# A change to a kernel

A Trainium2 kernel in raw Bass. Each change is traced through the code before it is run; then its result is given, and at the end why.

## The inputs

From the reference program:

~~~python
D_MODEL = 1024
BATCH = 1
SEQ = 512
DEPTH = 1
HEAD_DIM = 64
D_MIX = D_MODEL
A_HEADS = D_MIX // 2 // HEAD_DIM
A_KV = A_HEADS // 4
B_HEADS = D_MIX // 2 // HEAD_DIM
B_KV = B_HEADS // 4
D_A = A_HEADS * HEAD_DIM
D_B = B_HEADS * HEAD_DIM
KV_A = A_KV * HEAD_DIM
KV_B = B_KV * HEAD_DIM
N_HEADS_TOTAL = A_HEADS + B_HEADS
SWA_WINDOW = 128
ATTN_BLOCK = 128
CMP_LEN = 32
CMP_STRIDE = 16
CMP_HIDDEN = 256
SEL_LEN = 64
SEL_TOPK = 16
NSA_WINDOW = 512
NSA_Q_CHUNK = 32
N_NSA_BRANCHES = 3
N_BUCKETS = 32
MAX_DISTANCE = 128
FORCE_BONUS = 1e4
EPS = 1e-6
PROJ_SIZES = (D_A, KV_A, KV_A, D_A,
              D_B, KV_B, KV_B, KV_B, KV_B, KV_B, KV_B, D_B, B_HEADS * N_NSA_BRANCHES)
D_PROJ = sum(PROJ_SIZES)
CONV_WIDTH = D_MODEL
CONV_K = 3
RET_HEADS = 4
RET_QK_DIM = D_MODEL // RET_HEADS
RET_V_DIM = 2 * RET_QK_DIM
RET_QK = RET_HEADS * RET_QK_DIM
RET_V = RET_HEADS * RET_V_DIM
CHUNK = 128
ROPE_BASE = 10000.0
D_FF = -(-8 * D_MODEL // (3 * 256)) * 256
def setup_inputs(seed=0):
    out = dict(first_inputs(seed))
    for name, value in second_inputs(seed + 1).items():
        if name != "x":
            out[name + "_2"] = value
    return out
def setup_inputs(seed=0):
    import zlib
    import numpy as np
    out = dict(_drawn_inputs(seed))
    spreads = {}
    factors = {'b_ada': 8.0,
     'norm_gain': 3.95,
     'b_nsa_gate': 8.0,
     'q_gain_a': 8.0,
     'k_gain_a': 8.0,
     'sinks': 32.564,
     'q_gain_b': 8.0,
     'k_gain_cmp': 8.0,
     'k_gain_sel': 8.0,
     'k_gain_win': 8.0,
     'cmp_pos_k': 8.0,
     'w_cmp_k1': 3.727,
     'w_cmp_k2': 3.877,
     'rel_bias': 2.795,
     'g_ret_2': 14.527,
     'g_ffn_2': 5.334}
    for name, (base, spread) in spreads.items():
        noise = np.random.default_rng([zlib.crc32(name.encode()), seed]).standard_normal(out[name].shape)
        drawn = base * np.exp(spread * noise) if base else spread * noise
        out[name] = __import__('jax').numpy.asarray(drawn.astype(out[name].dtype))
    for name, factor in factors.items():
        out[name] = (out[name] * factor).astype(out[name].dtype)
    return out
~~~

## The kernel

This version passes the check below. Parts that the changes do not touch are left out, as marked.

~~~python
from contextlib import ExitStack
import numpy as np
import concourse.bass as bass
from concourse import mybir
F32 = mybir.dt.float32
F32R = mybir.dt.float32r
ACT = mybir.ActivationFunctionType
ALU = mybir.AluOpType
AX = mybir.AxisListType.X
P = 128
S = 512
NI = S // P
D = 1024
KT = D // P
SLOTS = 4
AHEAD = 2
HD = 64
# ... lines 18 to 22 left out
RET_HEADS = 4
STRIP = S + (NI - 1) * P
D_FF = 2816
FT = D_FF // P
KC, VC, KA, VA, KS, VS, KW, VW, QA, QB, ZA, ZB = 0, 1, 2, 3, 4, 5, 6, 7, 8, 12, 16, 20
IN_COLS = [1792, 1920, 512, 640, 2048, 2176, 2304, 2432]
Q_COLS = [0, 1280]
Z_COLS = [768, 2560]
GB_COL = 3072
GA_COL, GR_COL = 9216, 10240
# ... lines 33 to 39 stand in the diff
_, O_Z, O_GB, O_WO, O_CONV, O_YA, O_QKV, O_GATE, O_YR, O_O, O_FF, O_DOWN = (
    sum(PHASE_OUTS[:n]) for n in range(len(PHASE_OUTS)))
N_OUTS = sum(PHASE_OUTS)
U_PAIRED = 18
NORM_TILES = [QA, QA + 1, QA + 2, QA + 3, QB, QB + 1, QB + 2, QB + 3, KA, KS, KW]
NORM_GAINS = [0, 0, 0, 0, 1, 1, 1, 1, 2, 4, 5]
NORM_GROUPS = [(0, 4), (4, 8), (8, 11)]
# ... lines 47 to 54 stand in the diff
class Step:
    def __init__(self, s):
        self.group, n = divmod(s, 8)
        self.i, self.branch = divmod(self.group, 3)
        self.j, self.g = divmod(n, 2)
        self.head = 4 * self.g + self.j
# ... lines 61 to 70 left out
class Own:
    def __init__(self, eng, sem):
        self.eng, self.sem, self.base, self.n, self.it, self.per = eng, sem, 0, 0, None, 0
# ... lines 74 to 77 left out
    def wait(self):
        v = self.base + self.n
        self.eng.wait_ge(self.sem, v if self.it is None else self.it * self.per + v)
    def begin(self, it, per, first=0):
        self.base += self.n
        self.n, self.it, self.per = 0, it, per
        self.base -= first * per
        self.first = first
    def end(self, count):
        assert self.n == self.per, (self.n, self.per)
        self.base += self.first * self.per + count * self.per
        self.n, self.it = 0, None
def at(it, per, base):
    return base if it is None else it * per + base
def hybrid_block(nc, x, c, w_ada, b_ada, norm_gain, w_in, b_nsa_gate, q_gain_a, k_gain_a, sinks,
# ... lines 93 to 98 left out
    with ExitStack() as stack:
        KB = 1024
        BASE = 16512
        def sb(name, shape, kb, dt=F32):
            return nc.alloc_sbuf_tensor_at(name, shape, dt, offset=BASE + int(kb * KB))
        def sem(name):
            return stack.enter_context(nc.semaphore(name))
        raw = sb("w_raw", [P, SLOTS, KT, P], 0)
        whi = sb("w_hi", [P, SLOTS, KT, P], 16, F32R)
        wlo = sb("w_lo", [P, SLOTS, KT, P], 32, F32R)
# ... lines 109 to 114 left out
        col = const("columns", [P, N_VEC])
# ... lines 116 to 129 left out
        msq = const("mean_squares", [P, NI])
        rstd = const("rstd", [P, NI])
# ... lines 132 to 146 left out
        lg = const("log_decay", [P, 8])
# ... lines 148 to 156 left out
        R = 60
# ... lines 158 to 191 left out
        g_hi = sb("g_hi", [P, KT, S], R, F32R)
        g_lo = sb("g_lo", [P, KT, S], R + 16, F32R)
# ... lines 194 to 198 left out
        tt = sb("temps", [P, 5, S], R + 88)
        a_hi = sb("a_hi", [P, KT, S], R + 99, F32R)
        a_lo = sb("a_lo", [P, KT, S], R + 115, F32R)
        ret = sb("ret", [P, 16, S], R + 48)
        ret_hi = sb("ret_hi", [P, 16, S], R + 48, F32R)
        ret_lo = sb("ret_lo", [P, 16, S], R + 99, F32R)
# ... lines 205 to 211 stand in the diff
        k_hi = sb("k_hi", [P, 2, S], R + 107, F32R)
        k_lo = sb("k_lo", [P, 2, S], R + 111, F32R)
        v_hi = sb("v_hi", [P, NI, S], R + 115, F32R)
# ... lines 215 to 221 stand in the diff
        head_sum = sb("head_sum", [P, S], R + 88)
        head_sq = sb("head_sq", [P, 2, S], R + 90)
        head_ssq = sb("head_ssq", [P, S], R + 94)
        val = sb("ret_val", [P, S], R + 96)
        val2 = sb("ret_val2", [P, S], 56)
        val3 = sb("ret_val3", [P, S], 58)
        sig_r = sb("sigmoid_r", [P, KT, S], R + 131)
# ... lines 229 to 241 left out
        ps = nc.alloc_psum_tensor("ps", [P, 8, S], F32)
        raw_in = [sem(f"raw_in{s}") for s in range(SLOTS)]
        raw_in2 = [sem(f"raw_in2_{s}") for s in range(SLOTS)]
        hi_done, lo_done = sem("hi_done"), sem("lo_done")
        unit_done = sem("unit_done")
        evac = sem("evac")
# ... lines 248 to 264 left out
        def pe_unit(pe, it, per, u, per_o, o, mov_hi, mov_lo, kts=KT, k0=0, first=True, last=True,
                    hi_sem=None, lo_sem=None, base=0):
            slot, bank = u % SLOTS, ps[:, o % 4]
            pe.wait_ge(hi_done, at(it, per, u + 1))
            pe.wait_ge(lo_done, at(it, per, u + 1))
            if first and o >= 4:
                pe.wait_ge(evac, at(it, per_o, o - 3))
            passes = ((whi, mov_hi, hi_sem), (wlo, mov_hi, None), (whi, mov_lo, lo_sem))
            for n, (w, mov, ready) in enumerate(passes):
                for k in range(kts):
                    if ready is not None:
                        pe.wait_ge(ready, base + k0 + k + 1)
                    mm = pe.matmul(bank, w[:, slot, k], mov[:, k0 + k],
                                   start=first and n == 0 and k == 0,
                                   stop=last and n == 2 and k == kts - 1)
            mm.then_inc(unit_done, 1)
        def act_convert(act, it, per, u, kts=KT):
            slot = u % SLOTS
            act.wait_ge(raw_in[slot], at(it, 4 * per, 16 * (u // SLOTS + 1)))
            if u < U_PAIRED:
                act.wait_ge(raw_in2[slot], at(it, 4 * per, 16 * (u // SLOTS + 1)))
            if u >= SLOTS:
                act.wait_ge(unit_done, at(it, per, u - 3))
            act.activation(whi[:, slot, 0:kts], raw[:, slot, 0:kts], ACT.Copy).then_inc(hi_done, 1)
        def dve_convert(dve, it, per, u, kts=KT):
            slot = u % SLOTS
            dve.wait_ge(hi_done, at(it, per, u + 1))
            nc.vector.tensor_tensor(wlo[:, slot, 0:kts], raw[:, slot, 0:kts], whi[:, slot, 0:kts].bitcast(F32),
                                    ALU.subtract).then_inc(lo_done, 1)
        def act_out(act, it, per, u, dst, o, func, scale=1.0):
            count = at(it, per, u + 1)
            apart(act, it)
            act.wait_ge(unit_done, count)
            act.activation(dst, ps[:, o % 4], func, scale=scale).then_inc(evac, 1)
# ... lines 299 to 304 stand in the diff
            return t[:, bass.ds(it * per + n, 1)].rearrange("p a n -> p (a n)")
        def col_of(t, it, per, n):
            return t[:, n:n + 1] if it is None else t[:, bass.ds(it * per + n, 1)]
        w_in_v = w_in[0].rearrange("(k p) n -> p k n", p=P)
        w_out_v = w_out[0].rearrange("(k p) n -> p k n", p=P)
        w_in2_v = w_in_2[0].rearrange("(k p) n -> p k n", p=P)
# ... lines 311 to 319 left out
        def _(sp):
            for first, src in ((V_C, c), (V_ADA, b_ada), (V_NORM, norm_gain)):
                n = src.shape[1] // P
                sp.dma_start(vec[first:first + n, :], src.rearrange("a (m p) -> (a m) p", p=P)).then_inc(m["vec_in"], 16)
            sp.dma_start(x_tok[:], x[0].rearrange("(i p) d -> p i d", p=P)).then_inc(m["x_in"], 16)
            for k in range(KT):
                sp.dma_start(ada[:, k], w_ada_v[:, k, 0:2048]).then_inc(ada_in[k // 2], 16)
            def load(it, per, u, src, kts=KT):
                slot = u % SLOTS
                if u >= SLOTS:
                    converted = at(it, per, u - 3)
                    apart(sp, it)
                    sp.wait_ge(hi_done, converted)
                    sp.wait_ge(lo_done, converted)
                sp.dma_start(raw[:, slot, 0:kts], src).then_inc(raw_in[slot], 16)
            def load_pair(u, dst, dst2, src, src2):
                if u >= SLOTS:
                    sp.wait_ge(hi_done, u - 3)
# ... lines 338 to 343 stand in the diff
            for u in range(4):
                load_halves(u, IN_COLS[u])
            sp.wait_ge(m["line_out"], 16)
            sp.wait_ge(m["far_done"], 1)
            for k in range(0, KT, 4):
                sp.dma_start(ada_g[:, k:k + 4], w_ada_v[:, k:k + 4, 2048:3072]).then_inc(m["adag_in"], 16)
# ... lines 350 to 363 left out
            def wide(n):
                return bass.ds(n, P)
            with sp.Fori(0, 2) as it:
                for k in range(4):
                    load(it, 4, U_WO + k, w_out_v[:, :, wide(it * 512 + k * P)])
            with sp.Fori(0, 2) as it:
                for t in range(4):
                    for n, off in enumerate((0, 2048, 1024)):
                        load(it, 12, U_CONV + 3 * t + n, w_in2_v[:, :, wide(it * 512 + off + t * P)])
            with sp.Fori(0, 4) as it:
# ... lines 374 to 394 stand in the diff
                    load(it, 8, U_YR + k, w_yr_v[:, 8 * half:8 * half + 8, wide(it * 512 + (k // 2) * P)])
            with sp.Fori(0, 2) as it:
                for k in range(4):
                    load(it, 4, U_O + k, w_o_v[:, :, wide(it * 512 + k * P)])
            with sp.Fori(0, FT // 2) as it:
                for t in range(2):
                    load(it, 4, U_FF + 2 * t, w_g_v[:, :, wide(it * 256 + t * P)])
                    load(it, 4, U_FF + 2 * t + 1, w_u_v[:, :, wide(it * 256 + t * P)])
# ... lines 403 to 407 left out
            for n, i in enumerate(FIN_ORDER):
                sp.wait_ge(m["fin_a"], n + 1)
                sp.wait_ge(m["fin_d"], n + 1)
                sp.dma_start(out[0].rearrange("(i p) d -> p i d", p=P)[:, i], out_tok[:, i]).then_inc(m["out_done"], 16)
            sp.wait_ge(m["out_done"], 16 * NI)
        @block.gpsimd
        def _(pool):
# ... lines 415 to 426 left out
            own(g.affine_select(out=half_sel[:, 0:1], in_=half_sel[:, 0:1], compare_op=ALU.is_ge, fill=0.0,
                                base=HD - 1, pattern=[[0, 1]], channel_multiplier=-1))
            own(g.affine_select(out=half_sel[:, 1:2], in_=half_sel[:, 1:2], compare_op=ALU.is_ge, fill=0.0,
                                base=-HD, pattern=[[0, 1]], channel_multiplier=1))
# ... lines 431 to 455 left out
            def rsqrt(dst, src, n, parts=P):
                return g.tensor_tensor(dst, src, minus_half[0:parts, :].to_broadcast([parts, n]), ALU.pow)
# ... lines 458 to 468 left out
            for n, (w, t) in enumerate(((w_cmp_k1, KC), (w_cmp_v1, VC))):
# ... lines 470 to 472 left out
                pool.wait_ge(evac, t + 1)
# ... lines 474 to 479 left out
            for n, (a, b) in enumerate(NORM_GROUPS):
                if n == 1:
                    pool.wait_ge(m["kms_done"], 1)
                    rsqrt(kc_rs[0:NC_PAD, :], kc_ms[0:NC_PAD, :], 2, NC_PAD).then_inc(m["krs_done"], 1)
                pool.wait_ge(m["hms_done"], n + 1)
                rsqrt(rstd_h[:, 8 * a:8 * b], msq_h[:, 8 * a:8 * b], 8 * (b - a)).then_inc(m["hrs_done"], 1)
            def norm_rs(q):
                pool.wait_ge(nrm["ms_done"], q + 1)
                rsqrt(rstd[:], msq[:], NI).then_inc(nrm["rs_done"], 1)
            norm_rs(0)
            pool.dma_start(cos_t[:], rope_cos).then_inc(m["tab_in"], 16)
            pool.dma_start(sin_t[:], rope_sin).then_inc(m["tab_in"], 16)
            pool.wait_ge(nrm["t_done"], KT)
            pool.dma_start(x1_dram, x_t[:]).then_inc(m["spill_done"], 16)
            pool.wait_ge(m["al_done"], 8)
            g.iota(delta[:], [[1, STRIP]], base=-(NI - 1) * P, channel_multiplier=-1,
# ... lines 496 to 522 stand in the diff
            norm_rs(2)
        @block.scalar
        def _(act):
            a = nc.scalar
            act.wait_ge(m["col_done"], 1)
            a.activation(csilu[:], col[:, V_C:V_C + 8], ACT.Silu).then_inc(m["csilu_done"], 1)
            for h in range(16):
                act.wait_ge(m["line_mm"], h + 1)
                a.activation(line[:, h], ps[:, 4 + h % 3, 0:LINE], ACT.Copy).then_inc(m["line_ev"], 1)
            act.wait_ge(m["line_ev"], 16)
            a.activation(line_far[:], line[:, 8:16, 0:1].rearrange("p h n -> p (h n)"), ACT.Copy).then_inc(m["far_done"], 1)
            act.wait_ge(m["x_in"], 16)
            for i in range(NI):
                if i:
                    act.wait_ge(m["sumsq_done"], i)
                a.activation(sqx[:], x_tok[:, i], ACT.Square, accum_out=sumsq[:, i:i + 1]).then_inc(m["sumsq_done"], 1)
            for k in range(KT):
                act.wait_ge(m["x_tr"], k + 1)
                a.activation(x_t[:, k], ps[:, k % 4], ACT.Copy).then_inc(m["x_ev"], 1)
# ... lines 542 to 633 left out
            def out_and_square(it, per, u, per_o, o, q, t, scale):
                act_out(act, it, per, u, t[:, o % 2], o, ACT.Copy, scale)
                count = at(it, per_o, q * KT + o - NORM_O[q] + 1)
                apart(act, it)
                act.wait_ge(nrm["x_done"], count)
                a.activation(t[:, 2 + o % 2], tile_of(x_t, it, per_o, o - NORM_O[q]), ACT.Square).then_inc(nrm["xsq_done"], 1)
            def round_norm(q, dst, t):
                for k in range(KT):
                    act.wait_ge(nrm["t_done"], q * KT + k + 1)
                    a.activation(dst[:, k], t[:, k], ACT.Copy).then_inc(nrm["h_done"], 1)
# ... lines 644 to 650 left out
            with act.Fori(0, 2) as it:
                for t in range(4):
# ... lines 653 to 655 left out
                    count = at(it, 4, t + 1)
                    apart(act, it)
                    act.wait_ge(m["af_done"], count)
                    a.activation(tile_of(a_hi, it, 4, t), tt[:, t % 2], ACT.Copy).then_inc(m["ah_done"], 1)
            with act.Fori(0, 4) as it:
                for t in range(2):
                    act_convert(act, it, 4, U_YA + 2 * t + AHEAD)
                    act_out(act, it, 4, U_YA + 2 * t, tt[:, t], O_YA + 2 * t, ACT.Sigmoid)
# ... lines 664 to 723 stand in the diff
                    if k % 2:
                        act_out(act, it, 8, U_YR + k, yr_t[:, (k // 2) % 2], O_YR + k // 2, ACT.Copy)
                        count = at(it, 4, k // 2 + 1)
                        apart(act, it)
                        act.wait_ge(m["mg_done"], count)
                        a.activation(tile_of(m_hi, it, 4, k // 2), mg_t[:], ACT.Copy).then_inc(m["mh_done"], 1)
            with act.Fori(0, 2) as it:
# ... lines 731 to 734 left out
            with act.Fori(0, FT // 2) as it:
                for t in range(2):
# ... lines 737 to 740 left out
                    count = at(it, 2, t + 1)
                    apart(act, it)
                    act.wait_ge(m["prod_done"], count)
                    a.activation(tile_of(act_hi, it, 2, t), tt[:, 4], ACT.Copy).then_inc(m["fh_done"], 1)
# ... lines 745 to 755 left out
        def _(dve):
# ... lines 757 to 825 left out
            def cmp_input(n):
# ... lines 827 to 832 left out
                for half in range(2):
                    src = bass.AP(shifted[:].tensor, shifted[:, half, 0:1].offset,
# ... lines 835 to 935 left out
            for s in range(STEPS):
# ... lines 937 to 961 left out
                if G >= 0 and part in (2, 3, 4):
# ... lines 963 to 974 left out
                    elif part == 3:
# ... lines 976 to 982 left out
                        dst = o_tmp if branch else oa
# ... lines 984 to 1063 left out
            with dve.Fori(0, 2) as it:
                own.begin(it, 16)
                for t in range(4):
# ... lines 1067 to 1082 left out
                    dve.wait_ge(evac, at(it, 12, O_CONV + 3 * t + 3))
# ... lines 1084 to 1086 left out
                    v.tensor_tensor(tile_of(a_lo, it, 4, t), tt[:, t % 2], tile_of(a_hi, it, 4, t).bitcast(F32),
                                    ALU.subtract).then_inc(m["al_done"], 1)
                    dve.wait_ge(m["al_done"], at(it, 4, t + 1))
                own.end(2)
            with dve.Fori(0, 4) as it:
                own.begin(it, 2)
                for t in range(2):
                    dve_convert(dve, it, 4, U_YA + 2 * t + AHEAD)
                    dve_convert(dve, it, 4, U_YA + 2 * t + 1 + AHEAD)
                    dve.wait_ge(evac, at(it, 4, O_YA + 2 * t + 2))
                    own(v.tensor_tensor(tile_of(ya, it, 2, t), tt[:, t], tt[:, 2 + t], ALU.mult))
                own.end(4)
# ... lines 1099 to 1112 stand in the diff
                            own(ins)
                        else:
# ... lines 1115 to 1198 stand in the diff
                    dve_convert(dve, it, 8, U_YR + k + AHEAD)
                    if k % 2:
                        t = k // 2
                        dve.wait_ge(evac, at(it, 4, O_YR + t + 1))
                        own(v.tensor_tensor(yr_t[:, t % 2], yr_t[:, t % 2], tile_of(sig_r, it, 4, t), ALU.mult))
                        own.wait()
                        v.tensor_tensor(mg_t[:], yr_t[:, t % 2], tile_of(ya, it, 4, t), ALU.add).then_inc(m["mg_done"], 1)
                        dve.wait_ge(m["mh_done"], at(it, 4, t + 1))
                        v.tensor_tensor(tile_of(m_lo, it, 4, t), mg_t[:], tile_of(m_hi, it, 4, t).bitcast(F32),
                                        ALU.subtract).then_inc(m["ml_done"], 1)
# ... lines 1209 to 1217 left out
            with dve.Fori(0, FT // 2) as it:
                for t in range(2):
                    dve_convert(dve, it, 4, U_FF + 2 * t + AHEAD)
                    dve_convert(dve, it, 4, U_FF + 2 * t + 1 + AHEAD)
                    dve.wait_ge(evac, at(it, 4, O_FF + 2 * t + 2))
# ... lines 1223 to 1241 left out
        def _(pe):
            def trans(dst, src, parts=P):
                return pe.transpose(dst, src, ident[0:parts, 0:parts])
            def blk(i):
                return slice(i * P, (i + 1) * P)
            def row_on_half(g, bank, cols, src, parts=P):
                wide = src.to_broadcast([parts, HD])
# ... lines 1249 to 1442 left out
            with pe.Fori(0, 2) as it:
                for k in range(4):
                    pe_unit(pe, it, 4, U_WO + k, 4, O_WO + k, y_hi, y_lo)
            norm(0, tt)
            with pe.Fori(0, 2) as it:
                for k in range(12):
                    pe_unit(pe, it, 12, U_CONV + k, 12, O_CONV + k, g_hi, g_lo,
                            hi_sem=nrm["h_done"] if k == 0 else None, lo_sem=nrm["l_done"] if k == 0 else None)
            with pe.Fori(0, 4) as it:
                for t in range(2):
# ... lines 1453 to 1503 stand in the diff
                    half = k % 2
                    pe_unit(pe, it, 8, U_YR + k, 4, O_YR + k // 2, ret_hi, ret_lo, k0=8 * half, first=half == 0,
                            last=half == 1, hi_sem=m["rh_done"] if k < 2 else None, lo_sem=m["rl_done"] if k < 2 else None)
            with pe.Fori(0, 2) as it:
                for k in range(4):
                    pe_unit(pe, it, 4, U_O + k, 4, O_O + k, m_hi, m_lo,
                            hi_sem=m["mh_done"] if k == 0 else None, lo_sem=m["ml_done"] if k == 0 else None)
            norm(1, tt_o)
            with pe.Fori(0, FT // 2) as it:
                for k in range(4):
                    pe_unit(pe, it, 4, U_FF + k, 4, O_FF + k, f_hi, f_lo,
                            hi_sem=nrm["h_done"] if k == 0 else None, lo_sem=nrm["l_done"] if k == 0 else None,
                            base=KT)
# ... lines 1517 to 1578 left out
~~~

## The check

Each version is built for the chip and then run in the instruction-level simulator with its race detector on. The run must end, and the outputs must be finite and agree with the reference within bounds. A version can fail by a data race, a semaphore race, a deadlock, NaN or inf, wrong values, a read of memory that it has not written, or a refusal by the build. The simulator fills memory that was never written with NaN and refuses most reads of bytes that still belong to an earlier tile.

## Change 1, to the kernel above

~~~diff
--- before.py
+++ after.py
@@ -33,7 +33,7 @@
 V_C, V_ADA, V_NORM, V_CONV, V_RET, V_MIX, V_FFN, V_FIN, V_GAIN = 0, 8, 32, 40, 64, 80, 88, 96, 104
 N_VEC = 110
 VEC_DMAS, VEC2_DMAS = 3, 19
-PHASE_OUTS = (16, 8, 1, KT, 3 * KT, 2 * KT, 8 * RET_HEADS, 16 + KT, KT, KT, 2 * FT, KT)
+PHASE_OUTS = (16, 8, 1, KT, 3 * KT, 2 * KT, 4 * RET_HEADS, 16 + KT, KT, KT, 2 * FT, KT)
 PHASE_UNITS = (16, 8, 1, KT, 3 * KT, 2 * KT, 8 * RET_HEADS, 16 + KT, 2 * KT, KT, 2 * FT, 3 * KT)
 _, U_Z, U_GB, U_WO, U_CONV, U_YA, U_QKV, U_GATE, U_YR, U_O, U_FF, U_DOWN = (
     sum(PHASE_UNITS[:n]) for n in range(len(PHASE_UNITS)))
@@ -47,8 +47,7 @@
 BCAST_AT = {18: (0, 1), 19: (2, 3), 20: (4, 5), 21: (6, 7), 22: (8, 9), 23: (10,)}
 NORM_O = [O_WO, O_O, O_DOWN]
 FIN_ORDER = (1, 2, 3, 0)
-RS_BANK = [4, 5, (O_QKV + 4) % 4, (O_QKV + 5) % 4]
-PV_BANK = [5, 6, 7, 4]
+RS_BANK = [(O_QKV + j) % 4 for j in range(4)]
 N_GROUPS = 3 * NI
 N_ATT = 8 * N_GROUPS
 STEPS = N_ATT + 9
@@ -205,7 +204,7 @@
         strip = sb("strip", [P, STRIP], R + 80)
         delta = sb("delta", [P, STRIP], R + 83.5)
         strip2 = sb("strip2", [P, STRIP], R + 87)
-        v_t = sb("v_t", [P, 2, S], R + 91)
+        q_raw = sb("q_raw", [P, 2, S], R + 91)
         p_f = sb("p_f", [P, 2, S], R + 95)
         q_hi = sb("q_hi", [P, 2, S], R + 99, F32R)
         q_lo = sb("q_lo", [P, 2, S], R + 103, F32R)
@@ -215,7 +214,7 @@
         v_lo = sb("v_lo", [P, NI, S], R + 123, F32R)
         p_hi = sb("p_hi", [P, NI, S], R + 131, F32R)
         p_lo = sb("p_lo", [P, NI, S], R + 139, F32R)
-        qk_raw = sb("qk_raw", [P, 4, S], R + 131)
+        k_raw = sb("k_raw", [P, 2, S], R + 131)
         rot_t = sb("rot_t", [P, 2, S], R + 139)
         rot_o = sb("rot_o", [P, 2, S], R + 143)
         sg = sb("silu_g", [P, 4, S], R + 80)
@@ -299,6 +298,8 @@
         def apart(eng, it):
             if it is not None:
                 eng.wait_ge(hi_done, 1)
+        def half_rows(t, u):
+            return t[:, u % SLOTS].rearrange("p k n -> p (k n)").rearrange("p (a n) -> p a n", a=2)
         def tile_of(t, it, per, n):
             if it is None:
                 return t[:, n]
@@ -338,6 +339,10 @@
                     sp.wait_ge(lo_done, u - 3)
                 sp.dma_start(dst, src).then_inc(raw_in[u % SLOTS], 16)
                 sp.dma_start(dst2, src2).then_inc(raw_in2[u % SLOTS], 16)
+            def load_rows(u, src):
+                sp.wait_ge(hi_done, u - 3)
+                sp.wait_ge(lo_done, u - 3)
+                sp.dma_start(half_rows(raw, u), src).then_inc(raw_in[u % SLOTS], 16)
             def load_halves(u, cut):
                 r, w = raw[:, u % SLOTS], w_in_v[:, :, cut:cut + P]
                 load_pair(u, r[:, 0:4], r[:, 4:8], w[:, 0:4], w[:, 4:8])
@@ -374,21 +379,16 @@
                 for t in range(2):
                     load(it, 4, U_YA + 2 * t, w_in2_v[:, :, wide(it * 256 + GA_COL + t * P)])
                     load(it, 4, U_YA + 2 * t + 1, w_ya_v[:, :, wide((it * 2 + t) * P)])
-            with sp.Fori(0, 4) as it:
-                for k in range(8):
-                    if k < 4:
-                        cut = it * 256 + (3072 + 1024 * (k // 2) + (k % 2) * P)
-                    else:
-                        cut = it * 512 + (5120 + (k - 4) * P)
-                    load(it, 8, U_QKV + k, w_in2_v[:, :, wide(cut)])
-            with sp.Fori(0, 2) as it:
-                for k in range(12):
-                    h, n = divmod(k, 6)
-                    if n >= 2:
-                        cut = it * 1024 + (7168 + h * 512 + (n - 2) * P)
-                    else:
-                        cut = it * 512 + (GR_COL + h * 256 + n * P)
-                    load(it, 12, U_GATE + k, w_in2_v[:, :, wide(cut)])
+            for h in range(RET_HEADS):
+                for k in range(4):
+                    cut = h * 256 + 3072 + 1024 * (k // 2) + (k % 2) * P
+                    load(None, 0, U_QKV + 8 * h + k, w_in2_v[:, :, cut:cut + P])
+                for c2 in range(4):
+                    load_rows(U_QKV + 8 * h + 4 + c2, w_in2_v[:, 2 * c2:2 * c2 + 2, 5120 + 512 * h:5632 + 512 * h])
+            for h in range(RET_HEADS):
+                for n in range(6):
+                    cut = 7168 + h * 512 + (n - 2) * P if n >= 2 else GR_COL + h * 256 + n * P
+                    load(None, 0, U_GATE + 6 * h + n, w_in2_v[:, :, cut:cut + P])
             with sp.Fori(0, 2) as it:
                 for k in range(8):
                     half = k % 2
@@ -496,27 +496,25 @@
                    allow_small_or_imprecise_dtypes=True).then_inc(m["delta_done"], 1)
             pool.wait_ge(m["spill_done"], 16)
             hown = Own(pool, m["pool_own2"])
-            pool.wait_ge(m["ret_ev"], 16)
-            with pool.Fori(0, 2) as it:
-                hown.begin(it, 6)
-                for hh in range(2):
-                    r = [tile_of(ret, it, 8, 4 * hh + t) for t in range(4)]
-                    hown(g.tensor_tensor(head_sum[:], r[0], r[1], ALU.add))
-                    hown.wait()
-                    hown(g.tensor_tensor(head_sum[:], head_sum[:], r[2], ALU.add))
-                    hown.wait()
-                    g.tensor_tensor(head_sum[:], head_sum[:], r[3], ALU.add).then_inc(m["hsum_done"], 1)
-                    pool.wait_ge(m["hsq_done"], at(it, 8, 4 * hh + 2))
-                    g.tensor_tensor(head_ssq[:], head_sq[:, 0], head_sq[:, 1], ALU.add).then_inc(m["hpair_done"], 1)
-                    pool.wait_ge(m["hpair_done"], at(it, 2, hh + 1))
-                    pool.wait_ge(m["hsq_done"], at(it, 8, 4 * hh + 3))
-                    hown(g.tensor_tensor(head_ssq[:], head_ssq[:], head_sq[:, 0], ALU.add))
-                    hown.wait()
-                    pool.wait_ge(m["hsq_done"], at(it, 8, 4 * hh + 4))
-                    g.tensor_tensor(head_ssq[:], head_ssq[:], head_sq[:, 1], ALU.add).then_inc(m["hssq_done"], 1)
-                    pool.wait_ge(m["rms2_done"], at(it, 2, hh + 1))
-                    rsqrt(rstd[:], msq[:], NI).then_inc(m["rrs_done"], 1)
-            hown.end(2)
+            for h in range(RET_HEADS):
+                pool.wait_ge(m["ret_ev"], 4 * h + 4)
+                if h:
+                    pool.wait_ge(m["mu_mm"], h)
+                hown(g.tensor_tensor(head_sum[:], ret[:, 4 * h], ret[:, 4 * h + 1], ALU.add))
+                hown.wait()
+                hown(g.tensor_tensor(head_sum[:], head_sum[:], ret[:, 4 * h + 2], ALU.add))
+                hown.wait()
+                g.tensor_tensor(head_sum[:], head_sum[:], ret[:, 4 * h + 3], ALU.add).then_inc(m["hsum_done"], 1)
+                pool.wait_ge(m["hsq_done"], 4 * h + 2)
+                g.tensor_tensor(head_ssq[:], head_sq[:, 0], head_sq[:, 1], ALU.add).then_inc(m["hpair_done"], 1)
+                pool.wait_ge(m["hpair_done"], h + 1)
+                pool.wait_ge(m["hsq_done"], 4 * h + 3)
+                hown(g.tensor_tensor(head_ssq[:], head_ssq[:], head_sq[:, 0], ALU.add))
+                hown.wait()
+                pool.wait_ge(m["hsq_done"], 4 * h + 4)
+                g.tensor_tensor(head_ssq[:], head_ssq[:], head_sq[:, 1], ALU.add).then_inc(m["hssq_done"], 1)
+                pool.wait_ge(m["rms2_done"], h + 1)
+                rsqrt(rstd[:], msq[:], NI).then_inc(m["rrs_done"], 1)
             pool.wait_ge(m["rl_done"], 16)
             pool.dma_start(x1_back[:], x1_dram).then_inc(m["back_in"], 16)
             norm_rs(1)
@@ -664,60 +662,56 @@
                     act_convert(act, it, 4, U_YA + 2 * t + 1 + AHEAD)
                     act_out(act, it, 4, U_YA + 2 * t + 1, tt[:, 2 + t], O_YA + 2 * t + 1, ACT.Copy)
             act.wait_ge(m["spill_done"], 16)
-            with act.Fori(0, RET_HEADS) as it:
-                def p_round(j):
-                    act.wait_ge(m["pm_done"], at(it, 4, j + 1))
-                    a.activation(p_hi[:, j], p_f[:, j % 2], ACT.Copy).then_inc(m["ph_done"], 1)
-                def v_round(t):
-                    act.wait_ge(m["vtr_mm"], at(it, 4, t + 1))
-                    a.activation(v_hi[:, :, t * P:(t + 1) * P],
-                                 ps[:, 4 + t].rearrange("p (j e) -> p j e", j=NI), ACT.Copy).then_inc(m["vh_done"], 1)
+            def ret_out(h):
+                for t in range(4):
+                    act.wait_ge(m["rpv_mm"], 4 * h + t + 1)
+                    a.activation(ret[:, 4 * h + t], ps[:, 4 + t], ACT.Copy).then_inc(m["ret_ev"], 1)
+            for h in range(RET_HEADS):
                 for k in range(8):
-                    act_convert(act, it, 8, U_QKV + k + AHEAD)
-                    dst = qk_raw[:, k] if k < 4 else v_t[:, k % 2]
-                    act_out(act, it, 8, U_QKV + k, dst, O_QKV + k, ACT.Copy)
+                    u = U_QKV + 8 * h + k
+                    act_convert(act, None, 0, u + AHEAD)
+                    if k == 0 and h == 0:
+                        act.wait_ge(lo_done, u + AHEAD + 1)
+                    if k < 4:
+                        act_out(act, None, 0, u, (q_raw if k < 2 else k_raw)[:, k % 2], O_QKV + 4 * h + k, ACT.Copy)
+                    if k == 0 and h:
+                        ret_out(h - 1)
                     if k == 1:
-                        act.wait_ge(m["strip_done"], at(it, 1, 1))
+                        act.wait_ge(m["strip_done"], h + 1)
                         a.activation(strip[:], strip[:], ACT.Exp).then_inc(m["decay_done"], 1)
                     if k in (3, 5):
                         dst = q_hi if k == 3 else k_hi
-                        act.wait_ge(m["rot_done"], at(it, 2, (k - 1) // 2))
+                        act.wait_ge(m["rot_done"], 2 * h + (k - 1) // 2)
                         for t in range(2):
                             a.activation(dst[:, t], rot_o[:, t], ACT.Copy).then_inc(m["qkh_done"], 1)
-                    if k >= 5:
-                        v_round(k - 5)
-                for j in range(3):
-                    p_round(j)
-                v_round(3)
-                p_round(3)
-                for t in range(4):
-                    count = at(it, 4, t + 1)
-                    apart(act, it)
-                    act.wait_ge(m["rpv_mm"], count)
-                    a.activation(tile_of(ret, it, 4, t), ps[:, PV_BANK[t]], ACT.Copy).then_inc(m["ret_ev"], 1)
-            with act.Fori(0, 2) as it:
-                for k in range(12):
-                    hh, n = divmod(k, 6)
-                    act_convert(act, it, 12, U_GATE + k + AHEAD)
+                    if k == 6:
+                        for j in range(4):
+                            act.wait_ge(m["pm_done"], 4 * h + j + 1)
+                            a.activation(p_hi[:, j], p_f[:, j % 2], ACT.Copy).then_inc(m["ph_done"], 1)
+                    if k == 7:
+                        act.wait_ge(unit_done, u + 1)
+                        for j in range(NI):
+                            a.activation(v_hi[:, j], ps[:, 4 + j], ACT.Copy).then_inc(m["vh_done"], 1)
+            for h in range(RET_HEADS):
+                for n in range(6):
+                    u, o = U_GATE + 6 * h + n, O_GATE + 6 * h + n
+                    act_convert(act, None, 0, u + AHEAD)
                     if n >= 2:
-                        act_out(act, it, 12, U_GATE + k, sg[:, n - 2], O_GATE + k, ACT.Silu)
+                        act_out(act, None, 0, u, sg[:, n - 2], o, ACT.Silu)
                     else:
-                        act_out(act, it, 12, U_GATE + k, tile_of(sig_r, it, 4, 2 * hh + n), O_GATE + k, ACT.Sigmoid)
+                        act_out(act, None, 0, u, sig_r[:, 2 * h + n], o, ACT.Sigmoid)
+                    if n == 0 and h == 0:
+                        ret_out(RET_HEADS - 1)
                     if n == 1:
                         for t in range(4):
-                            act.wait_ge(m["sub_done"], at(it, 8, 4 * hh + t + 1))
+                            act.wait_ge(m["sub_done"], 4 * h + t + 1)
                             if t >= 2:
-                                count = at(it, 2, hh + 1)
-                                apart(act, it)
-                                act.wait_ge(m["hpair_done"], count)
-                            a.activation(head_sq[:, t % 2], tile_of(ret, it, 8, 4 * hh + t), ACT.Square).then_inc(m["hsq_done"], 1)
+                                act.wait_ge(m["hpair_done"], h + 1)
+                            a.activation(head_sq[:, t % 2], ret[:, 4 * h + t], ACT.Square).then_inc(m["hsq_done"], 1)
                     if n == 5:
                         for t in range(4):
-                            count = at(it, 8, 4 * hh + t + 1)
-                            apart(act, it)
-                            act.wait_ge(m["val_done"], count)
-                            a.activation(tile_of(ret_hi, it, 8, 4 * hh + t), (val2, val3)[t % 2][:],
-                                         ACT.Copy).then_inc(m["rh_done"], 1)
+                            act.wait_ge(m["val_done"], 4 * h + t + 1)
+                            a.activation(ret_hi[:, 4 * h + t], (val2, val3)[t % 2][:], ACT.Copy).then_inc(m["rh_done"], 1)
             with act.Fori(0, 2) as it:
                 for k in range(8):
                     act_convert(act, it, 8, U_YR + k + AHEAD)
@@ -1099,14 +1093,13 @@
             dve.wait_ge(m["delta_done"], 1)
             dve.wait_ge(m["tab_in"], 32)
             own.wait()
-            with dve.Fori(0, RET_HEADS) as it:
-                own.begin(it, 12)
-                def rotate(r):
+            for h in range(RET_HEADS):
+                def rotate(x):
                     for n, (x0, x1, op) in enumerate(((cos_t, sin_t, ALU.subtract), (sin_t, cos_t, ALU.add))):
                         if n:
                             own.wait()
-                        own(v.tensor_tensor(rot_t[:, 0], qk_raw[:, r], x0[:], ALU.mult))
-                        own(v.tensor_tensor(rot_t[:, 1], qk_raw[:, r + 1], x1[:], ALU.mult))
+                        own(v.tensor_tensor(rot_t[:, 0], x[:, 0], x0[:], ALU.mult))
+                        own(v.tensor_tensor(rot_t[:, 1], x[:, 1], x1[:], ALU.mult))
                         own.wait()
                         ins = v.tensor_tensor(rot_o[:, n], rot_t[:, 0], rot_t[:, 1], op)
                         if n == 0:
@@ -1115,84 +1108,80 @@
                             ins.then_inc(m["rot_done"], 1)
                 def rest(hi, lo, base):
                     for t in range(2):
-                        dve.wait_ge(m["qkh_done"], at(it, 4, base + t + 1))
+                        dve.wait_ge(m["qkh_done"], 4 * h + base + t + 1)
                         v.tensor_tensor(lo[:, t], rot_o[:, t], hi[:, t].bitcast(F32), ALU.subtract).then_inc(m["qkl_done"], 1)
-                def v_rest(t):
-                    dve.wait_ge(m["vh_done"], at(it, 4, t + 1))
-                    cut = slice(t * P, (t + 1) * P)
-                    v.tensor_tensor(v_lo[:, :, cut], ps[:, 4 + t].rearrange("p (j e) -> p j e", j=NI),
-                                    v_hi[:, :, cut].bitcast(F32), ALU.subtract).then_inc(m["vl_done"], 1)
                 def p_mult(j):
                     if j >= 2:
-                        dve.wait_ge(m["pl_done"], at(it, 4, j - 1))
-                    dve.wait_ge(m["rs_mm"], at(it, 4, j + 1))
+                        dve.wait_ge(m["pl_done"], 4 * h + j - 1)
+                    dve.wait_ge(m["rs_mm"], 4 * h + j + 1)
                     cut = (NI - 1 - j) * P
                     v.scalar_tensor_tensor(out=p_f[:, j % 2], in0=ps[:, RS_BANK[j]], scalar=0.0625,
                                            in1=strip[:, cut:cut + S], op0=ALU.mult, op1=ALU.mult).then_inc(m["pm_done"], 1)
                 def p_rest(j):
-                    dve.wait_ge(m["ph_done"], at(it, 4, j + 1))
+                    dve.wait_ge(m["ph_done"], 4 * h + j + 1)
                     v.tensor_tensor(p_lo[:, j], p_f[:, j % 2], p_hi[:, j].bitcast(F32), ALU.subtract).then_inc(m["pl_done"], 1)
                 for k in range(8):
-                    dve_convert(dve, it, 8, U_QKV + k + AHEAD)
+                    dve_convert(dve, None, 0, U_QKV + 8 * h + k + AHEAD)
                     if k == 0:
-                        own(v.tensor_scalar(strip[:], delta[:], 0.0, col_of(lg, it, 1, 0), ALU.max, ALU.mult))
-                        own(v.tensor_scalar(strip2[:], delta[:], 0.0, col_of(lg, it, 1, 4), ALU.min, ALU.mult))
+                        own(v.tensor_scalar(strip[:], delta[:], 0.0, lg[:, h:h + 1], ALU.max, ALU.mult))
+                        own(v.tensor_scalar(strip2[:], delta[:], 0.0, lg[:, 4 + h:5 + h], ALU.min, ALU.mult))
                         own.wait()
                         v.tensor_tensor(strip[:], strip[:], strip2[:], ALU.add).then_inc(m["strip_done"], 1)
-                    if k in (2, 4):
-                        dve.wait_ge(evac, at(it, 8, O_QKV + k))
-                        rotate(k - 2)
+                    if k == 2:
+                        dve.wait_ge(evac, O_QKV + 4 * h + 2)
+                        rotate(q_raw)
                     if k == 3:
                         rest(q_hi, q_lo, 0)
+                    if k == 4:
+                        dve.wait_ge(evac, O_QKV + 4 * h + 4)
+                        rotate(k_raw)
                     if k == 5:
                         rest(k_hi, k_lo, 2)
-                    if k in (5, 6):
-                        v_rest(k - 5)
-                dve.wait_ge(m["decay_done"], at(it, 1, 1))
-                p_mult(0)
-                p_mult(1)
-                p_rest(0)
-                v_rest(2)
-                p_mult(2)
-                p_rest(1)
-                v_rest(3)
-                p_mult(3)
-                p_rest(2)
-                p_rest(3)
-                own.end(RET_HEADS)
-            with dve.Fori(0, 2) as it:
-                own.begin(it, 8)
-                for k in range(12):
-                    hh, n = divmod(k, 6)
-                    dve_convert(dve, it, 12, U_GATE + k + AHEAD)
+                    if k == 6:
+                        dve.wait_ge(m["decay_done"], h + 1)
+                        p_mult(0)
+                        p_mult(1)
+                        p_rest(0)
+                        p_mult(2)
+                        p_rest(1)
+                        p_mult(3)
+                        p_rest(2)
+                        p_rest(3)
+                    if k == 7:
+                        for j in range(NI):
+                            dve.wait_ge(m["vh_done"], 4 * h + j + 1)
+                            v.tensor_tensor(v_lo[:, j], ps[:, 4 + j], v_hi[:, j].bitcast(F32),
+                                            ALU.subtract).then_inc(m["vl_done"], 1)
+            for h in range(RET_HEADS):
+                for n in range(6):
+                    dve_convert(dve, None, 0, U_GATE + 6 * h + n + AHEAD)
                     if n == 1:
-                        dve.wait_ge(m["mu_mm"], at(it, 2, hh + 1))
+                        dve.wait_ge(m["mu_mm"], h + 1)
                         for t in range(4):
-                            r = tile_of(ret, it, 8, 4 * hh + t)
+                            r = ret[:, 4 * h + t]
                             v.tensor_tensor(r, r, ps[:, 4], ALU.subtract).then_inc(m["sub_done"], 1)
                     if n == 4:
-                        dve.wait_ge(m["rst_mm"], at(it, 2, hh + 1))
+                        dve.wait_ge(m["rst_mm"], h + 1)
                         v.tensor_scalar(msq[:], ps[:, 5, 0:NI], 1.0 / 512, EPS, ALU.mult, ALU.add).then_inc(m["rms2_done"], 1)
                     if n == 5:
-                        dve.wait_ge(m["rbc_mm"], at(it, 2, hh + 1))
-                        dve.wait_ge(evac, at(it, 12, O_GATE + 6 * hh + 6))
+                        dve.wait_ge(m["rbc_mm"], h + 1)
+                        dve.wait_ge(evac, O_GATE + 6 * h + 6)
                         def ret_rest(t):
-                            dve.wait_ge(m["rh_done"], at(it, 8, 4 * hh + t + 1))
-                            v.tensor_tensor(tile_of(ret_lo, it, 8, 4 * hh + t), (val2, val3)[t % 2][:],
-                                            tile_of(ret_hi, it, 8, 4 * hh + t).bitcast(F32), ALU.subtract).then_inc(m["rl_done"], 1)
+                            dve.wait_ge(m["rh_done"], 4 * h + t + 1)
+                            v.tensor_tensor(ret_lo[:, 4 * h + t], (val2, val3)[t % 2][:],
+                                            ret_hi[:, 4 * h + t].bitcast(F32), ALU.subtract).then_inc(m["rl_done"], 1)
                         for t in range(4):
-                            own(v.scalar_tensor_tensor(out=val[:], in0=tile_of(ret, it, 8, 4 * hh + t),
-                                                       scalar=col_of(col, it, 8, V_RET + 4 * hh + t), in1=ps[:, 6],
-                                                       op0=ALU.mult, op1=ALU.mult))
+                            c1 = V_RET + 4 * h + t
+                            own(v.scalar_tensor_tensor(out=val[:], in0=ret[:, 4 * h + t], scalar=col[:, c1:c1 + 1],
+                                                       in1=ps[:, 6], op0=ALU.mult, op1=ALU.mult))
                             own.wait()
                             if t >= 2:
-                                dve.wait_ge(m["rl_done"], at(it, 8, 4 * hh + t - 1))
+                                dve.wait_ge(m["rl_done"], 4 * h + t - 1)
                             v.tensor_tensor((val2, val3)[t % 2][:], val[:], sg[:, t], ALU.mult).then_inc(m["val_done"], 1)
                             if t:
                                 ret_rest(t - 1)
-                            dve.wait_ge(m["val_done"], at(it, 8, 4 * hh + t + 1))
+                            dve.wait_ge(m["val_done"], 4 * h + t + 1)
                         ret_rest(3)
-                own.end(2)
             with dve.Fori(0, 2) as it:
                 own.begin(it, 4)
                 for k in range(8):
@@ -1453,51 +1442,65 @@
                     pe_unit(pe, it, 4, U_YA + 2 * t, 4, O_YA + 2 * t, g_hi, g_lo)
                     pe_unit(pe, it, 4, U_YA + 2 * t + 1, 4, O_YA + 2 * t + 1, a_hi, a_lo,
                             hi_sem=m["ah_done"] if t == 0 else None, lo_sem=m["al_done"] if t == 0 else None)
-            with pe.Fori(0, RET_HEADS) as it:
-                def v_trans(t):
-                    pe.wait_ge(evac, at(it, 8, O_QKV + 5 + t))
-                    for j in range(NI):
-                        mm = trans(ps[:, 4 + t, blk(j)], v_t[:, t % 2, blk(j)])
-                    mm.then_inc(m["vtr_mm"], 1)
-                def scores(j):
+            def v_unit(h, c2):
+                u = U_QKV + 8 * h + 4 + c2
+                pe.wait_ge(hi_done, u + 1)
+                pe.wait_ge(lo_done, u + 1)
+                if h and c2 == 0:
+                    pe.wait_ge(m["ret_ev"], 4 * h)
+                for j in range(NI):
+                    for n, (x, w) in enumerate(((g_hi, whi), (g_hi, wlo), (g_lo, whi))):
+                        for kk in range(2):
+                            mm = pe.matmul(ps[:, 4 + j], x[:, 2 * c2 + kk, blk(j)], half_rows(w, u)[:, kk],
+                                           start=c2 == 0 and n == 0 and kk == 0, stop=c2 == 3 and n == 2 and kk == 1)
+                mm.then_inc(unit_done, 1)
+            def scores(h):
+                pe.wait_ge(m["qkl_done"], 4 * h + 4)
+                for j in range(4):
                     for n, (k, q) in enumerate(((k_hi, q_hi), (k_lo, q_hi), (k_hi, q_lo))):
                         for t in range(2):
                             mm = pe.matmul(ps[:, RS_BANK[j]], k[:, t, blk(j)], q[:, t], start=n == 0 and t == 0,
                                            stop=n == 2 and t == 1)
                     mm.then_inc(m["rs_mm"], 1)
-                for k in range(8):
-                    pe_unit(pe, it, 8, U_QKV + k, 8, O_QKV + k, g_hi, g_lo)
-                    if k >= 5:
-                        v_trans(k - 5)
-                pe.wait_ge(m["qkl_done"], at(it, 4, 4))
-                for j in range(4):
-                    if j < 2:
-                        pe.wait_ge(m["vl_done"], at(it, 4, j + 1))
-                    scores(j)
-                v_trans(3)
-                pe.wait_ge(m["pm_done"], at(it, 4, 2))
+            def read_out(h):
                 for t in range(4):
-                    if t in (1, 2):
-                        pe.wait_ge(m["vl_done"], at(it, 4, t + 2))
                     for n, (w, p) in enumerate(((v_hi, p_hi), (v_lo, p_hi), (v_hi, p_lo))):
                         for j in range(NI):
-                            if t == 0 and n != 1:
-                                pe.wait_ge(m["ph_done" if n == 0 else "pl_done"], at(it, 4, j + 1))
-                            mm = pe.matmul(ps[:, PV_BANK[t]], w[:, j, blk(t)], p[:, j], start=n == 0 and j == 0,
+                            if t == 0:
+                                pe.wait_ge(m[("ph_done", "vl_done", "pl_done")[n]], 4 * h + j + 1)
+                                if n == 0:
+                                    pe.wait_ge(m["vl_done"], 4 * h + 1)
+                                    pe.wait_ge(m["vh_done"], 4 * h + j + 1)
+                            mm = pe.matmul(ps[:, 4 + t], w[:, j, blk(t)], p[:, j], start=n == 0 and j == 0,
                                            stop=n == 2 and j == NI - 1)
                     mm.then_inc(m["rpv_mm"], 1)
-            with pe.Fori(0, 2) as it:
-                for k in range(12):
-                    hh, n = divmod(k, 6)
-                    pe_unit(pe, it, 12, U_GATE + k, 12, O_GATE + k, g_hi, g_lo)
+            for h in range(RET_HEADS):
+                for k in range(4):
+                    if h:
+                        pe.wait_ge(m["pm_done"], 4 * h - 3 + k)
+                    pe_unit(pe, None, 0, U_QKV + 8 * h + k, 0, O_QKV + 4 * h + k, g_hi, g_lo)
+                    if k == 0 and h:
+                        read_out(h - 1)
+                for c2 in range(3):
+                    v_unit(h, c2)
+                scores(h)
+                v_unit(h, 3)
+            for h in range(RET_HEADS):
+                for n in range(6):
+                    if h == 0 and n < 4:
+                        pe.wait_ge(m["pm_done"], 4 * RET_HEADS - 3 + n)
+                    pe_unit(pe, None, 0, U_GATE + 6 * h + n, 0, O_GATE + 6 * h + n, g_hi, g_lo)
+                    if h == 0 and n == 0:
+                        read_out(RET_HEADS - 1)
+                        pe.wait_ge(m["ret_ev"], 4 * RET_HEADS)
                     if n == 0:
-                        pe.wait_ge(m["hsum_done"], at(it, 2, hh + 1))
+                        pe.wait_ge(m["hsum_done"], h + 1)
                         pe.matmul(ps[:, 4], mean512[:], head_sum[:], start=True, stop=True).then_inc(m["mu_mm"], 1)
                     if n == 3:
-                        pe.wait_ge(m["hssq_done"], at(it, 2, hh + 1))
+                        pe.wait_ge(m["hssq_done"], h + 1)
                         column_sums(5, head_ssq, NI).then_inc(m["rst_mm"], 1)
                     if n == 5:
-                        pe.wait_ge(m["rrs_done"], at(it, 2, hh + 1))
+                        pe.wait_ge(m["rrs_done"], h + 1)
                         rows_bc(6).then_inc(m["rbc_mm"], 1)
             with pe.Fori(0, 2) as it:
                 for k in range(8):
~~~

### Trace

1. Hunks in order.
 - `PHASE_OUTS` for QKV falls from 32 to 16, so outputs from `O_GATE` on shift.
 - `RS_BANK` becomes `[(O_QKV + j) % 4 ...]` and `PV_BANK` goes, so read-out uses banks 4..7.
 - `v_t` becomes `q_raw` at R+91. `qk_raw` becomes a 4 KiB `k_raw` at R+131.
 - `half_rows` and `load_rows` view a weight slot as [P, 2, 512].
 - SP loads for QKV and gate are unrolled.
 - Pool's per-head sums are unrolled; `ret_ev >= 16` becomes `4 * h + 4`.
 - Act, DVE and PE QKV and gate loops are unrolled. V is now made directly as tokens by columns, and `read_out(h - 1)` runs inside head h.

2. Constants. `PHASE_OUTS` sums give O_Z 16, O_GB 24, O_WO 25, O_CONV 33, O_YA 57, O_QKV 73, O_GATE 89, O_YR 113. The QKV phase now evacuates through `evac` only for k < 4, so 4 heads times 4 is 16, which agrees. `PHASE_UNITS` keeps 8 per head: 4 plain units and 4 `v_unit`. `RS_BANK` is [1, 2, 3, 0], and unit k of head h uses bank (73+4h+k)%4, which is `RS_BANK[k]`.

3. Loading. `load_rows` waits for `hi_done` and `lo_done` at `u - 3`, so unit u-4 in the slot has been converted. It adds 16 to `raw_in[u % SLOTS]` once, and `act_convert` expects `16 * (u // SLOTS + 1)`. For u = 77: slot 1, count 320, twenty loads into slot 1 (units 1, 5, ..., 77). The source `w_in2_v[:, 2c2:2c2+2, 512 columns]` has shape [P, 2, 512], as does `half_rows`. The counts close.

4. V matmuls. Stationary `x[:, 2*c2+kk, blk(j)]` is [128, 128] and moving `half_rows(w, u)[:, kk]` is [128, 512], with output one bank of 512 fp32. Each bank 4+j gets `start` only at c2 0, n 0, kk 0, and `stop` at c2 3. Scores between `v_unit(h, 2)` and `v_unit(h, 3)` go to banks 0..3. The Trainium skill's PSUM page says `first_mm` clears only its own bank's bits, so the open groups survive. The result, tokens by 512 columns, is what `v_hi[:, j]` needs.

5. Could scores overwrite a bank before it is evacuated? `scores` waits for `qkl_done >= 4h+4`. That needs `rest(k_hi, ...)`, which follows `rotate(k_raw)` after `evac >= O_QKV + 4h + 4`. All four units have left by then. Conversely the next head's unit k waits for `pm_done >= 4h-3+k`, so the score in that bank has been read.

6. Could `read_out(h-1)` overwrite V in bank 4? At t = 0, j = 0 it waits for `vl_done >= 4h'+1` and `vh_done >= 4h'+1` (h' = h-1) before the first matmul. The n = 1 pass waits for all four `vl_done`, so banks 5..7 are free at t = 1. `v_unit(h, 0)` waits for `ret_ev >= 4h`, so the read-outs have been copied away.

7. Deadlock in head 0. Act at k = 5 converts unit 7 after unit 3 and rounds k. DVE forms `k_lo`, PE runs units 4, 5, 6, whose conversions came at k = 2..4, then the scores. Act at k = 6 converts the next head's unit 0, needing `v_unit(0, 0)`, then waits for `pm_done`. DVE at k = 6 has that `hi_done` and runs `p_mult`. `v_unit(h, 3)` needs unit 7, converted at k = 5. No cycle shows. In head 1, Act at k = 0 waits for `rpv_mm`, and PE reaches `read_out(0)` just after unit 0.

8. Aliases inside QKV. `k_raw` (R+131..135) lies over `p_hi`. Act writes it at k = 2, after `ret_out(h-1)` waited for all four `rpv_mm`, so `p_hi` has been read. `rot_t` and `rot_o` (R+139..147) lie over `p_lo`; DVE writes them at k = 2 after `evac >= O_QKV+4h+2`, an Act increment behind the same `ret_out`. `q_raw` at R+91 lies over `tt`, and the `lo_done` wait at h = 0 places it after DVE's YA work. These are ordered.

9. Pool's earlier start. For h = 0 it waits only `pool.wait_ge(m["ret_ev"], 4)`, which Act meets at k = 0 of head 1. It then writes `head_sum`, at R+88 and 2 KiB, so R+88..90. Who else owns those bytes during heads 1..3? `strip2` is [P, STRIP] with STRIP = 512 + 3*128 = 896, or 3.5 KiB, at R+87, so R+87..90.5. The two overlap by the whole of `head_sum`.

10. DVE at k = 0 of every head writes `strip2` with `v.tensor_scalar(strip2[:], delta[:], ...)` and reads it back in the add that increments `strip_done`. In head 1, Act runs `ret_out(0)` before it waits for `strip_done >= 2`, so `ret_ev` = 4 implies nothing about that add. DVE's `strip2` write at h = 1 waits only for the conversion and its own semaphore, not for Pool. Pool and DVE therefore access R+88..90 unordered. The engines are independent processors, as the Trainium skill's overview page states, so only a semaphore could order them.

11. It is not just one head. The means matmul reads `head_sum` in the gate phase, at n = 0 of h = 0. DVE writes `strip2` again in heads 2 and 3, before that read, with no wait on `hsum_done`. So head 0's sum would be destroyed as well. The removed wait for 16 copies had kept Pool behind every `strip2` use.

12. Gate phase. At h = 0, n = 0 Act runs `act_out(..., sig_r[:, 0], ...)` after `unit_done` of gate unit 0, and only then `ret_out(RET_HEADS - 1)`. `sig_r` starts at R+131, the bytes of `p_hi[:, 0]`. PE issues `read_out(RET_HEADS - 1)` after that same unit, and it reads `p_hi[:, 0]`. No wait separates Act's write from PE's reads. This is a second unordered pair, and it spoils head 3's scores.

13. The rest, briefly. `own` outside a loop just counts on, and the following `begin(it, 4)` folds `n` into the base. Head h ≥ 1 of Pool waits for `mu_mm` before rewriting `head_sum`, and `mu_mm` for h = 0 waits for all `ret_ev` before it takes bank 4. No fault there.

14. Weighing. The printed lines show no build refusal and no deadlock. The `head_sum` and `strip2` overlap is met first, from head 1, with no ordering on any schedule; the `sig_r` and `p_hi` overlap follows in the gate phase. Both would also damage values, but the race detector should report the unordered accesses first. The forecast is a data race.

Verdict before the run: it fails with a data race (chance of passing: 3 in 100).

### Result

The version failed with a data race.

~~~text
RaceCondition: Single-core race (core 0)
WRITE(head_sum_158) without proper synchronization with prior op READ(strip2_143) which is DVE instruction #651, but this WRITE is only synchronized with DVE instructions through #647.
Prior Instruction I-4495 : DVE TensorTensor wait:S[dve_own]>=160 out=[dt.float32@strip_141_set:[[896, 128], [1, 896]]] in=[dt.float32@strip_141_set:[[896, 128], [1, 896]], dt.float32@strip2_143_set:[[896, 128], [1, 896]]] op=AluOpType.add  update:S[strip_done]++1
Current Instruction I-1093 :  PL TensorTensor wait:S[ret_ev]>=4 out=[dt.float32@head_sum_158_set:[[512, 128], [1, 512]]] in=[dt.float32@ret_138_set:[[8192, 128], [1, 512]], dt.float32@ret_138_set+512:[[8192, 128], [1, 512]]] op=AluOpType.add  update:S[pool_own2]++1
~~~

## Trying a fix

Steps 9 and 10 found this. The WRITE is Pool's first `head_sum` add, released by `ret_ev` >= 4 and covered through DVE #647; the prior READ is the `strip2` add, DVE #651, updating `strip_done`. A repair must restore the wait for all 16 copies, and order step 12's pair too.

~~~diff
--- before.py
+++ after.py
@@ -498,5 +498,5 @@
             hown = Own(pool, m["pool_own2"])
             for h in range(RET_HEADS):
-                pool.wait_ge(m["ret_ev"], 4 * h + 4)
+                pool.wait_ge(m["ret_ev"], 4 * RET_HEADS)
                 if h:
                     pool.wait_ge(m["mu_mm"], h)
@@ -697,10 +697,10 @@
                     u, o = U_GATE + 6 * h + n, O_GATE + 6 * h + n
                     act_convert(act, None, 0, u + AHEAD)
+                    if n == 0 and h == 0:
+                        ret_out(RET_HEADS - 1)
                     if n >= 2:
                         act_out(act, None, 0, u, sg[:, n - 2], o, ACT.Silu)
                     else:
                         act_out(act, None, 0, u, sig_r[:, 2 * h + n], o, ACT.Sigmoid)
-                    if n == 0 and h == 0:
-                        ret_out(RET_HEADS - 1)
                     if n == 1:
                         for t in range(4):
~~~

The sixteenth `ret_ev` follows Act's wait for `strip_done` >= 4, so every `strip2` read precedes Pool's sums. With `ret_out` first, `sig_r` is written only after `rpv_mm` reaches 16, when `p_hi` and `p_lo` have been read. PE's last read-out needs no evacuation of gate unit 0, so no cycle appears, and the `evac` counts stay. The remaining risk is a further overlap, or an omitted line tied to the old phase layout, which the first race hid. Chance of passing: 84 in 100.

The patched version passed the check.

The pass confirms that both pairs are ordered as the simulator checks them (not run on a chip). It cures the fault with the layout kept, but gives up the early start of head 0's sum; the other heads' sums wait for `mu_mm` anyway. The `ret_out` move was not tested alone. Another place (not run): a Pool wait for `strip_done` >= `RET_HEADS`, which DVE reaches at k = 0 of head 3. So the sentence before the patch that a repair must restore the wait for all 16 copies is too strong: any wait that puts Pool's first sum behind the last `strip2` read would do.

## Why change 1 failed

Buffers that share bytes and are used by different engines need a semaphore path from the last access of one to the first write of the other; the Trainium skill's overview page has engines synchronize only through semaphores. Before the change, `pool.wait_ge(m["ret_ev"], 16)` gave that path for `strip2`, and a whole QKV loop ending in the read-outs gave it for `sig_r`. On a chip `strip2`, `head_sum` or head 3's scores could be corrupted (not run).

The trace in hindsight. Steps 9 and 10 decided it and hold. Step 11's later overwrites in heads 2 and 3 follow from the code, but no run tested them separately.

Step 12's second fault is supported by the printed lines, though the failing run stopped before reporting it. The patched version mends it together with the first, so no run shows it alone. The pass also supports steps 2 to 8 as far as the simulator checks them.

To carry over. When a wait for a whole phase is split into per-head waits, or the last step of a phase moves into the next one, list every buffer sharing bytes with what may now be written earlier, and check that each other engine's remaining uses of those buffers are still ordered with that write.
